# A change to a kernel

A Trainium2 kernel in raw Bass. Each change is traced through the code before it is run; then its result is given, and at the end why.

## The inputs

From the reference program:

~~~python
D_MODEL = 1024
BATCH = 1
SEQ = 512
DEPTH = 2
HEAD_DIM = 64
FOX_HEADS = 6
DIFF_HEADS = 4
DIFF_QK_DIM = 32
DIFF_V_DIM = 64
DSA_HEADS = 6
DSA_KV_DIM = 64
IDX_HEADS = 4
IDX_DIM = 64
DSA_TOPK = 256
ROPE_THETA = 500000.0
ROPE_FRACTION = 4
Q_BLOCK = 128
NORM_EPS = 1e-6
FFN_HIDDEN = -(-8 * D_MODEL // (3 * 256)) * 256
MIX_WIDTH = FOX_HEADS * HEAD_DIM + DIFF_HEADS * DIFF_V_DIM + DSA_HEADS * HEAD_DIM
SPLIT_SIZES = (
    FOX_HEADS * HEAD_DIM,
    FOX_HEADS * HEAD_DIM,
    FOX_HEADS * HEAD_DIM,
    FOX_HEADS,
    DIFF_HEADS * 2 * DIFF_QK_DIM,
    DIFF_HEADS * 2 * DIFF_QK_DIM,
    DIFF_HEADS * DIFF_V_DIM,
    DSA_HEADS * HEAD_DIM,
    DSA_KV_DIM,
    DSA_KV_DIM,
    IDX_HEADS * IDX_DIM,
    IDX_DIM,
    IDX_HEADS,
)
IN_WIDTH = sum(SPLIT_SIZES)
DEPTH_2 = 1
CHUNK = 64
LEFT_CHUNKS = 8
BAND = LEFT_CHUNKS + 1
ATTN_HEADS = 8
D_ATTN = ATTN_HEADS * HEAD_DIM
MAX_REL = 256
REL_FUTURE = CHUNK - 1
N_REL = REL_FUTURE + MAX_REL + 1
N_BRANCH = 2
def setup_inputs(seed=0):
    out = dict(first_inputs(seed))
    for name, value in second_inputs(seed + 1).items():
        if name != "x":
            out[name + "_2"] = value
    return out
def setup_inputs(seed=0):
    import zlib
    import numpy as np
    out = dict(_drawn_inputs(seed))
    spreads = {}
    factors = {'fox_qn': 5.565,
     'fox_kn': 5.888,
     'diff_qn': 3.655,
     'diff_kn': 3.068,
     'diff_subln': 3.412,
     'dsa_qn': 8.0,
     'dsa_kn': 5.714,
     'mix_norm_gain_2': 3.372,
     'b_gate_2': 5.967,
     'q_gain_2': 8.0,
     'k_gain_2': 8.0,
     'rel_bias_2': 3.531,
     'ssm_lambda_re_2': 64.0,
     'ssm_lambda_im_2': 3.157,
     'ssm_b_re_2': 3.153,
     'ssm_b_im_2': 3.804,
     'ssm_c_re_2': 3.437,
     'ssm_c_im_2': 3.564,
     'b_glu_2': 26.963,
     'group_bias_2': 35.522,
     'expert_bias_2': 36.451,
     'ffn_norm_gain_2': 5.537}
    for name, (base, spread) in spreads.items():
        noise = np.random.default_rng([zlib.crc32(name.encode()), seed]).standard_normal(out[name].shape)
        drawn = base * np.exp(spread * noise) if base else spread * noise
        out[name] = __import__('jax').numpy.asarray(drawn.astype(out[name].dtype))
    for name, factor in factors.items():
        out[name] = (out[name] * factor).astype(out[name].dtype)
    return out
~~~

## The kernel

This version passes the check below. Parts that the changes do not touch are left out, as marked.

~~~python
import math
from contextlib import ExitStack
import concourse.bass as bass
from concourse import mybir
F32 = mybir.dt.float32
F32R = mybir.dt.float32r
ALU = mybir.AluOpType
ACT = mybir.ActivationFunctionType
AX = mybir.AxisListType.X
P = 128
SEQ = 512
TB = SEQ // P
D = 1024
KD = D // P
# ... lines 15 to 20 left out
FOX = 6
DIFF = 4
DIFF_D = 32
DSA = 6
IDX = 4
# ... lines 26 to 28 left out
FQ, FK, FV, FF, DQ, DK, DV, SQ, SK, SV, IQ, IK, IW = (sum(SPLITS[:n]) for n in range(len(SPLITS)))
HID = 256
HB = HID // P
# ... lines 32 to 38 left out
GROUPS, GROUP, STATE = 32, 16, 64
# ... lines 40 to 66 left out
        self.nc, self.ctx = nc, ctx
    def sb(self, name, shape, dt=F32, ctx=None, side=None):
        return (ctx or self.ctx).enter_context(self.nc.sbuf_tensor(name + self.tag, shape, dt, side=side))
    def psum(self, name, shape, ctx):
        return ctx.enter_context(self.nc.psum_tensor(name + self.tag, shape, F32))
    def sem(self, name, ctx):
        s = ctx.enter_context(self.nc.semaphore(name + self.tag))
        self.to_clear.append(s)
        return s
# ... lines 76 to 107 left out
def transpose_split(core, name, src, hi, lo, tiles, gain=None, gain_dram=None, norm=False, ahead=None, rows=None):
    nc = core.nc
    with ExitStack() as st:
# ... lines 111 to 118 left out
        half = core.sb(f"{name}_half", [P, TB], ctx=st)
# ... lines 120 to 125 left out
        turned = core.sem(f"{name}_turned", st)
# ... lines 127 to 129 left out
        with nc.Block() as block:
# ... lines 131 to 138 left out
            if norm:
                @block.gpsimd
                def _(pool):
                    nc.gpsimd.memset(half[:], -0.5).then_inc(rooted, 1)
                    for t in range(TB):
                        pool.wait_ge(squared_dve if t % 2 else squared, t // 2 + 1)
                        s_t = ss[:, t:t + 1]
                        nc.gpsimd.tensor_scalar(s_t, s_t, 1.0 / D, NORM_EPS, ALU.mult, ALU.add).then_inc(rooted, 1)
                        pool.wait_ge(rooted, 2 * t + 2)
                        nc.gpsimd.tensor_tensor(rstd[:, t:t + 1], s_t, half[:, t:t + 1], ALU.pow).then_inc(rooted, 1)
            @block.scalar
            def _(act):
# ... lines 151 to 156 left out
                for k in range(tiles):
                    act.wait_ge(turned, k + 1)
# ... lines 159 to 191 left out
            def _(pe):
                def turn(k, t):
                    last = nc.tensor.transpose(banks[k % 4][:, t * P:(t + 1) * P], xs[:, t, k * P:(k + 1) * P], ident)
                    if t == TB - 1:
                        last.then_inc(turned, 1)
# ... lines 197 to 206 left out
class FirstChunks:
    def __init__(self, core, name, chunk_dram, ctx):
        self.core, self.dram = core, chunk_dram
# ... lines 210 to 212 left out
    def load(self, sp, c):
        sp.dma_start(self.core.raw[c][:], self.dram(c)).then_inc(self.loaded[c], 16)
# ... lines 215 to 221 left out
class NextNorm:
    def __init__(self, core, name, slots, gain_row, banks, ctx):
        self.core, self.slots, self.gain_row, self.banks = core, slots, gain_row, banks
        self.gain_in, self.squared, self.rooted, self.scaled, self.turned, self.hi_done, self.lo_done = (
            core.sem(f"{name}_{n}", ctx) for n in ("gain_in", "squared", "rooted", "scaled", "turned", "hi_done", "lo_done"))
    def load_gain(self, sp, gain_dram):
        sp.dma_start(self.gain_row, gain_dram).then_inc(self.gain_in, 16)
    def half(self, t, h):
        bank = self.banks[2 * (t % 2) + h][:].rearrange("p (k n) -> p k n", n=P)
        cut = (slice(None), slice(4 * h, 4 * h + 4), slice(t * P, (t + 1) * P))
        return bank, self.core.h_hi[cut], self.core.h_lo[cut]
    def square(self, act, t):
        if t >= 2:
            act.wait_ge(self.turned, 2 * (t - 1))
        self.core.nc.scalar.activation(self.slots[t % 2], self.core.x[:, t, :], ACT.Square,
                                       accum_out=self.core.norm_ss[:, t:t + 1]).then_inc(self.squared, 1)
    def root(self, pool, t):
        s_t = self.core.norm_ss[:, t:t + 1]
        pool.wait_ge(self.squared, t + 1)
        self.core.nc.gpsimd.tensor_scalar(s_t, s_t, 1.0 / D, NORM_EPS, ALU.mult, ALU.add).then_inc(self.rooted, 1)
# ... lines 242 to 250 left out
    def turn(self, pe, t):
# ... lines 252 to 254 left out
        for h in range(2):
# ... lines 256 to 259 left out
            last.then_inc(self.turned, 1)
    def hi(self, act, t):
        for h in range(2):
            bank, hi, _ = self.half(t, h)
            act.wait_ge(self.turned, 2 * t + h + 1)
# ... lines 265 to 270 left out
class RouteNorm(NextNorm):
# ... lines 272 to 283 left out
    def out(self, act, t):
        for h in range(2):
            act.wait_ge(self.turned, 2 * t + h + 1)
# ... lines 287 to 303 left out
def feed_forward(core, name, groups, w_gate, w_up, w_down, next_chunk, next_gain):
# ... lines 305 to 307 left out
    with ExitStack() as st:
# ... lines 309 to 331 left out
        norm = NextNorm(core, f"{name}_norm", [raw_d[:, n, :] for n in range(2)], gain_row[:],
                        [up_ps[m][b] for b in range(HB) for m in range(2)], st)
        first = FirstChunks(core, f"{name}_next", next_chunk, st)
        with nc.Block() as block:
# ... lines 336 to 453 left out
            def _(pe):
# ... lines 455 to 468 left out
                def down(g, s, turns={}):
                    pe.wait_ge(lo_done, 3 * g + 2)
                    pe.wait_ge(hid_lo_done, HB * g + HB)
                    for n in range(NT):
# ... lines 473 to 482 left out
                        for t in turns.get(n, ()):
# ... lines 484 to 492 left out
MIX_COLS = (IDX * HEAD, 2 * HEAD + HEAD + IDX + FOX, 256, 256, 256, 256, 256, 256, 256, 256, 256)
MIX_IN = len(MIX_COLS)
MIX_WIDTH = 256
MIX_OUT = 4
MIX_CHUNKS = MIX_IN + MIX_OUT
FOXW = HEAD + 2
IDX_W = (IDX + 2) * HEAD
IDX_ALL = IDX_W + IDX + FOX
PARTS = ((0, 3), (3, 6), (6, KD))
# ... lines 502 to 515 stand in the diff
LAST = STEPS + 4
TURN_AT = {45: 0, 46: 1, 48: 2, 55: 3, 65: 4, 68: 5, 77: 6, LAST: 7}
OUT_AT = {}
for _n in range(8 * MIX_OUT):
    OUT_AT.setdefault(47 + 3 * _n // 2 if _n < 8 * (MIX_OUT - 1) else LAST, []).append(_n)
MIX_AT = (50, 60)
def head_units(a):
    if a < DIF0:
        return 2 * a, 2 * a + 1, 0, FOXW
    if a < DSA0:
        g, m = divmod(a - DIF0, 4)
# ... lines 527 to 532 stand in the diff
    h_hi, h_lo, w_hi, w_lo, w_raw = core.h_hi, core.h_lo, core.w_hi, core.w_lo, core.raw
    old = core.used_sems()
    HK = KD // 2
    HALF = MIX_WIDTH * KD // 2
    BLK = range(1, TB)
    with ExitStack() as st:
        fqk = core.sb("fox_qk", [P, TB, 2 * FOX, FOXW], ctx=st)
        dqk = core.sb("diff_qk", [P, TB, 4 * DIFF * DIFF_D], ctx=st)
# ... lines 541 to 548 stand in the diff
        half = core.sb("mix_half", [P, TB * 16], ctx=st)
        rope_a = core.sb("rope_a", [P, 2 * TB * (IDX + 1) * ROPE64], ctx=st)
        iw = core.sb("topk_iw", [P, TB, IDX], ctx=st)
        z, e, lf = (core.sb(f"forget_{n}", [P, TB, FOX], ctx=st) for n in "zel")
        work = core.sb("topk_work", [P, sum((i + 1) * P for i in BLK)], ctx=st)
        best = core.sb("topk_best", [P, TB, 8], ctx=st)
        prob = [core.sb(f"prob{i}", [P, (i + 1) * P], ctx=st) for i in range(TB)]
# ... lines 556 to 565 left out
        s_ps = [core.psum(f"s_ps{b}", [P, SEQ], st) for b in range(3)]
# ... lines 567 to 570 left out
        idx = o_flat[:, 0:TB * IDX_ALL].rearrange("p (t d) -> p t d", t=TB)
        iq_t = [o_flat[:, TB * IDX_ALL + n * SEQ:TB * IDX_ALL + (n + 1) * SEQ] for n in range(2)]
        ik_t = o_flat[:, TB * IDX_ALL + 2 * SEQ:TB * IDX_ALL + 3 * SEQ]
        relu = prob_t
        od = dqk[:].rearrange("p t (m d) -> p t m d", d=HEAD)
        o_hi, o_lo = h_hi, h_lo
        offs = {i: sum((b + 1) * P for b in range(1, i)) for i in BLK}
# ... lines 578 to 583 stand in the diff
        norm = NextNorm(core, "n2", [sqk[:].rearrange("p t d -> p (t d)")[:, n * D:(n + 1) * D] for n in range(2)],
                        fqk[:].rearrange("p t h d -> p (t h d)")[:, 0:D], [s_ps[0], s_ps[1], s_ps[2], t_ps[0]], st)
        hi_done, lo_done = sem("w_hi_done"), sem("w_lo_done")
        summed, evicted = sem("summed"), sem("evicted")
        squared, sq_summed, rooted, normed = sem("squared"), sem("sq_summed"), sem("rooted"), sem("normed")
        idx_ready, idx_turned, idx_out = sem("idx_ready"), sem("idx_turned"), sem("idx_out")
        idx_scored, relued, weighed = sem("idx_scored"), sem("relued"), sem("weighed")
        masked, found, taken = sem("masked"), sem("found"), sem("taken")
        zed, logged, lf_done, c_sum, c_done, ones = (sem(n) for n in ("zed", "logged", "lf_done", "c_sum", "c_done", "ones"))
        unit_turned, unit_out, unit_hi, unit_lo = (sem(n) for n in ("unit_turned", "unit_out", "unit_hi", "unit_lo"))
        scored, maxed, exped, turned = sem("scored"), sem("maxed"), sem("exped"), sem("turned")
        pt_dve, pt_act, valued, stored, inverted = (sem(n) for n in ("pt_dve", "pt_act", "valued", "stored", "inverted"))
        dotted, lam_exped, mixed, sub_squared, sub_meaned, sub_rooted, sub_done = (
# ... lines 597 to 602 stand in the diff
            order += [("unit", UNIT_AT[n])] if n in UNIT_AT else []
            order += [("ot", TURN_AT[n])] if n in TURN_AT else []
            order += [("dense", TB * c + t) for c, t, part in DENSE.get(n, ()) if part == 0]
            order += [("out", m) for m in OUT_AT.get(n, ())]
        place = {key: n for n, key in enumerate(order)}
        def bank(kind, i):
# ... lines 609 to 615 left out
        def dve_copies(n):
            return sum(1 for m in range(n) if m % TB < 2)
        def group(p):
            c = NORMED[p]
            if c < 5:
                a, b = ((0, 2), (2, FOX), (FOX, FOX + 4), (FOX + 4, 2 * FOX))[c - 1]
                return fqk[:, :, a:b, 0:HEAD], b - a, HEAD
            if c < 9:
# ... lines 624 to 629 stand in the diff
            @block.sync
            def _(sp):
# ... lines 632 to 643 stand in the diff
                sp.wait_ge(w_loaded[(MIX_CHUNKS + 1) % 2], 16 * ((MIX_CHUNKS + 1) // 2))
            @block.gpsimd
            def _(pool):
                def split_lo(c, h):
                    s = c % 2
                    pool.wait_ge(hi_done, split(c, h))
                    for q in range(2):
                        cols = slice(h * HALF + q * HALF // 2, h * HALF + (q + 1) * HALF // 2)
                        nc.gpsimd.tensor_tensor(w_lo[s][:, cols], w_raw[s][:, cols], w_hi[s][:, cols].bitcast(F32),
                                                ALU.subtract).then_inc(lo_done, 1)
                def norm_root(p):
                    _, heads, d = group(p)
                    r = root[p][:, 0:TB * heads]
                    pool.wait_ge(sq_summed, p + 1)
                    nc.gpsimd.tensor_scalar(r, r, 1.0 / d, NORM_EPS, ALU.mult, ALU.add).then_inc(rooted, 1)
# ... lines 659 to 669 stand in the diff
                                            ALU.subtract).then_inc(unit_lo, 1)
                nc.gpsimd.memset(half[:], -0.5).then_inc(ones, 1)
                nc.gpsimd.memset(fqk[:, :, 0:FOX, HEAD + 1:HEAD + 2], 1.0).then_inc(ones, 1)
                nc.gpsimd.memset(fqk[:, :, FOX:2 * FOX, HEAD:HEAD + 1], 1.0).then_inc(ones, 1)
                pool.wait_ge(ones, 1)
                for h in range(2):
# ... lines 676 to 686 left out
                for n in range(LAST + 1):
                    for p, c in enumerate(NORMED):
                        if SQUARE_AT.get(n - 1) == p:
                            norm_root(p)
                    if n in UNIT_AT:
                        unit(UNIT_AT[n])
                    if n - 1 in MIX_AT:
                        m = MIX_AT.index(n - 1)
                        pool.wait_ge(sub_meaned, m + 1)
                        nc.gpsimd.tensor_tensor(sub[m][:], sub[m][:], half[:, 0:2 * TB], ALU.pow).then_inc(sub_rooted, 1)
                    for c in SPLIT_AT:
                        if 0 <= n - SPLIT_AT[c] < 2:
                            split_lo(c, n - SPLIT_AT[c])
# ... lines 700 to 702 left out
            def _(act):
                def split_hi(c, h):
                    s = c % 2
                    cols = slice(h * HALF, (h + 1) * HALF)
# ... lines 707 to 710 left out
                    nc.scalar.copy(w_hi[s][:, cols], w_raw[s][:, cols]).then_inc(hi_done, 1)
                def heads_out(c, t, b, col, count):
                    src = b[:, col:col + count * HEAD].rearrange("p (h d) -> p h d", d=HEAD)
                    if c < 5 and not (c == 4 and col):
                        h0 = {1: 0, 2: 2, 3: FOX, 4: FOX + 4}[c]
                        return nc.scalar.copy(fqk[:, t, h0:h0 + count, 0:HEAD], src)
                    h0 = {4: 0, 5: 2, 8: FOX, 10: FOX + DIFF}[c]
                    return nc.scalar.copy(val[:, t, h0:h0 + count, :], src)
# ... lines 719 to 747 left out
                def unit_out_of(u):
                    r = unit_rows(u)
                    col = u % 2 if u < 16 else 5 if u == 18 else 4
                    col += 2 if 12 <= u < 16 else 0
                    act.wait_ge(unit_turned, u + 1)
                    if u == 0:
                        act.wait_ge(par_in, 48)
                    if u >= 2:
                        act.wait_ge(unit_lo, u - 1)
                    nc.scalar.activation(unit_in[u % 2][0:r, :], bank("unit", u)[0:r, :], ACT.Copy,
                                         scale=core.gain_t[0:r, col:col + 1]).then_inc(unit_out, 1)
                def relu_of(i):
                    for h in range(IDX):
# ... lines 761 to 764 left out
                        nc.scalar.activation(relu[m % 2][:, 0:(i + 1) * P], s_ps[m % 3][:, 0:(i + 1) * P], ACT.Relu,
                                             scale=HEAD ** -0.5).then_inc(relued, 1)
                def exp(n):
                    a, i = divmod(n, TB)
                    act.wait_ge(maxed, n + 1)
                    if a:
                        act.wait_ge(turned, n - TB + 1)
                    if a >= 2:
                        act.wait_ge(stored, a - 1)
                    nc.scalar.activation(prob[i][:], s_ps[n % 3][:, 0:(i + 1) * P], ACT.Exp, bias=neg_max[:, i:i + 1],
                                         scale=-1.0, accum_out=row_sum[a % 2][:, i:i + 1]).then_inc(exped, 1)
                def copy_pt(n):
                    width = (n % TB + 1) * P
                    act.wait_ge(turned, n + 1)
                    act.wait_ge(valued, n - 1)
                    nc.scalar.copy(prob_t[n % 2][:, 0:width], t_ps[n % 2][:, 0:width]).then_inc(pt_act, 1)
# ... lines 781 to 799 left out
                for m, dst in enumerate((iq_t[0], iq_t[1], ik_t)):
                    act.wait_ge(idx_turned, m + 1)
                    nc.scalar.copy(dst, bank("idx", m)[:]).then_inc(idx_out, 1)
# ... lines 803 to 814 left out
                for n in range(LAST + 1):
# ... lines 816 to 846 left out
            def _(dve):
# ... lines 848 to 871 left out
                def normalise(p, part):
                    v, heads, d = group(p)
                    turned = NORMED[p] >= 6
# ... lines 875 to 916 left out
                def score_max(n):
# ... lines 918 to 922 left out
                    dve.wait_ge(scored, n + 1)
# ... lines 924 to 927 left out
                def copy_pt(n):
                    width = (n % TB + 1) * P
                    dve.wait_ge(turned, n + 1)
                    if n >= 2:
                        dve.wait_ge(valued, n - 1)
                    nc.vector.tensor_copy(prob_t[n % 2][:, 0:width], t_ps[n % 2][:, 0:width]).then_inc(pt_dve, 1)
                def store(a):
# ... lines 935 to 937 left out
                    if a < DIF0:
                        dst = o[:, :, a * HEAD:(a + 1) * HEAD]
                    elif a < DSA0:
                        dst = od[:, :, a - DIF0, :]
                    else:
                        dst = o[:, :, (a - DIFF) * HEAD:(a - DIFF + 1) * HEAD]
# ... lines 944 to 956 left out
                fb = par[:, PAR["fox_fb"]:PAR["fox_fb"] + FOX].unsqueeze(1)
                nc.vector.tensor_tensor(z[:], idx[:, :, IDX_W + IDX:IDX_ALL], bcast(fb, [P, TB, FOX]), ALU.add).then_inc(zed, 1)
# ... lines 959 to 971 left out
                c_of = o_ps[:, 0:TB * FOX].rearrange("p (t h) -> p t h", t=TB).unsqueeze(3)
                nc.vector.tensor_scalar(fqk[:, :, 0:FOX, HEAD:HEAD + 1], c_of, HEAD ** 0.5, None, ALU.mult).then_inc(c_done, 1)
                nc.vector.tensor_scalar(fqk[:, :, FOX:2 * FOX, HEAD + 1:HEAD + 2], c_of, -HEAD ** 0.5, None, ALU.mult).then_inc(c_done, 1)
# ... lines 975 to 987 left out
                for n in range(LAST + 1):
# ... lines 989 to 1010 left out
                    if n in MIX_AT:
                        m = MIX_AT.index(n)
                        dve.wait_ge(stored, DIF0 + 4 * m + 4)
# ... lines 1014 to 1022 left out
                    if n - 3 in MIX_AT:
# ... lines 1024 to 1028 left out
                        c0 = (FOX + 2 * m) * HEAD
                        dst = o[:, :, c0:c0 + 2 * HEAD].rearrange("p t (m d) -> p t m d", d=HEAD)
                        nc.vector.tensor_tensor(dst, even, bcast(sub_gain[:].unsqueeze(1).unsqueeze(1), [P, TB, 2, HEAD]),
                                                ALU.mult).then_inc(sub_done, 1)
                    for m in OUT_AT.get(n, ()):
# ... lines 1034 to 1037 left out
                        if n == LAST and m % 8 == 3:
                            norm.scale(dve, 0)
                        if n == LAST and m % 8 == 5:
# ... lines 1041 to 1048 left out
            def _(pe):
# ... lines 1050 to 1054 left out
                def dense(c, t, part):
                    m, s, cols = TB * c + t, c % 2, MIX_COLS[c]
# ... lines 1057 to 1060 left out
                    for k in range(*PARTS[part]):
                        if c and t == 0 and k % HK == 0:
                            pe.wait_ge(lo_done, 2 * split(c, k // HK))
                        for n, (aw, ww) in enumerate(((h_hi, w_k[0]), (h_lo, w_k[0]), (h_hi, w_k[1]))):
                            last = nc.tensor.matmul(b[:, 0:cols], aw[:, k, t * P:(t + 1) * P], ww[:, k, 0:cols],
# ... lines 1066 to 1068 left out
                def turn_idx(m):
                    b = claim("idx", m)
                    for t in range(TB):
                        cols = slice(t * P, (t + 1) * P)
                        last = nc.tensor.transpose(b[:, cols], idx[:, t, m * P:(m + 1) * P], ident)
                    last.then_inc(idx_turned, 1)
                def turn_unit(u):
                    if u < 2 * FOX:
# ... lines 1077 to 1084 left out
                    for t in range(TB):
                        cols = slice(t * P, (t + 1) * P)
                        if u < 2 * FOX:
                            last = nc.tensor.transpose(b[0:FOXW, cols], fqk[:, t, u // 2 + FOX * (u % 2), :], ident)
                        elif u < 16:
                            c0 = 256 * (u % 2) + P * ((u - 12) // 2)
                            last = nc.tensor.transpose(b[:, cols], dqk[:, t, c0:c0 + P], ident)
                        else:
                            c0 = P * {16: 0, 17: 1, 18: 3, 19: 2}[u]
                            last = nc.tensor.transpose(b[:, cols], sqk[:, t, c0:c0 + P], ident)
                    last.then_inc(unit_turned, 1)
                def score_idx(i):
                    for h in range(IDX):
                        m, r = IDX * (i - 1) + h, slice(HEAD * (h % 2), HEAD * (h % 2 + 1))
                        if m >= 3:
                            pe.wait_ge(relued, m - 2)
                        nc.tensor.matmul(s_ps[m % 3][:, 0:(i + 1) * P], iq_t[h // 2][r, i * P:(i + 1) * P],
                                         ik_t[r, 0:(i + 1) * P], start=True, stop=True).then_inc(idx_scored, 1)
# ... lines 1103 to 1116 stand in the diff
                    if n >= 2:
                        copies = dve_copies(n - 1)
                        if (n - 2) % TB < 2:
                            pe.wait_ge(pt_dve, copies)
                        else:
                            pe.wait_ge(pt_act, n - 1 - copies)
                    for b in range(i + 1):
                        last = nc.tensor.transpose(t_ps[n % 2][:, b * P:(b + 1) * P], prob[i][:, b * P:(b + 1) * P], ident)
                    last.then_inc(turned, 1)
                def value(n):
# ... lines 1127 to 1132 left out
                    if i == 0:
                        if a:
                            pe.wait_ge(stored, a)
                        pe.wait_ge(evicted, TB * (1 + (4 if a < 2 else 5 if a < DIF0 else 8 if a < DSA0 else 10)))
                    v = a if a < DIF0 else FOX + (a - DIF0) // 2 if a < DSA0 else FOX + DIFF
# ... lines 1138 to 1141 left out
                def turn_out(k):
                    b = claim("ot", k)
                    if FOX <= 2 * k < FOX + DIFF:
                        pe.wait_ge(sub_done, k - FOX // 2 + 1)
                    else:
                        pe.wait_ge(stored, 2 * k + 2 if 2 * k < FOX else 2 * k + 2 + DIFF)
# ... lines 1148 to 1150 left out
                def out(m):
# ... lines 1152 to 1158 left out
                    for k in range(2):
                        for n, (aw, ww) in enumerate(((o_hi, w_k[0]), (o_lo, w_k[0]), (o_hi, w_k[1]))):
# ... lines 1161 to 1168 left out
                for t in range(TB):
                    for b in range(t + 1):
                        m = C_TRI if b == t else C_ONE
                        last = nc.tensor.matmul(o_ps[:, t * FOX:(t + 1) * FOX], const[:, m:m + P], lf[:, b, :],
# ... lines 1173 to 1191 left out
                for n in range(LAST + 1):
# ... lines 1193 to 1196 left out
                    if n in UNIT_AT:
                        turn_unit(UNIT_AT[n])
                    if n in TURN_AT:
                        turn_out(TURN_AT[n])
                    for c, t, part in DENSE.get(n, ()):
                        dense(c, t, part)
                    for m in OUT_AT.get(n, ()):
                        out(m)
                        if n == LAST and m % 8 == 5:
# ... lines 1206 to 1210 left out
def first_block(core, w, layer):
    with ExitStack() as lay:
        with ExitStack() as mix:
# ... lines 1214 to 1216 left out
            mixer(core, w, layer)
        feed_forward(core, "ffn", FFN_GROUPS, lambda g: w["w_gate"][layer, g], lambda g: w["w_up"][layer, g],
                     lambda g: w["w_down"][layer, g], lambda c: w["w_next"][layer, c], w["gain_next"][layer].partition_broadcast(P))
G_BIAS, PAR2_COLS = 0, ROUTES
F_GATE, F_GLU, F_D, FEATURE_COLS = 0, 2 * D // P, 2 * D // P + SQT, 2 * D // P + 2 * SQT
# ... lines 1222 to 1228 left out
W2_U, W2_Q, W2_K, W2_V, W2_G, W2_GLU, W2_A, W2_S, W2_OUT = (
    (0, 1), (2, 3), (4, 5), (6, 7), tuple(range(8, 16)), (16,), (17, 18), (19, 20), (21, 22, 23, 24))
# ... lines 1231 to 1234 left out
NC = SEQ // CH
# ... lines 1236 to 1246 left out
def second_mixer(core, w, last):
# ... lines 1248 to 1251 left out
    HALF = W2_COLS * KD // 2
    with ExitStack() as st:
# ... lines 1254 to 1257 left out
        half = core.sb("half2", [P, TB * 4], ctx=st)
# ... lines 1259 to 1285 left out
        fill, s_ps, t_ps, o_ps = banks[0:2], banks[2:5], banks[5:7], banks[7]
# ... lines 1287 to 1309 left out
        u_hi = [u[:, 0:SEQ] for u in units]
        u_lo = [u[:, SEQ:2 * SEQ] for u in units]
# ... lines 1312 to 1328 left out
        def sem(name):
            return core.sem(f"two_{name}", st)
# ... lines 1331 to 1345 left out
        unit_turned, unit_out, unit_hi, unit_lo = (sem(n) for n in ("unit_turned", "unit_out", "unit_hi", "unit_lo"))
        bias_done, scored, maxed, exped, turned = (sem(n) for n in ("bias_done", "scored", "maxed", "exped", "turned"))
# ... lines 1348 to 1352 left out
        norm = RouteNorm(core, "m2", [gate1a[:, n * D:(n + 1) * D] for n in range(2)], rel_bias[:, 0:D], banks[2:6],
                         [glu_in[:].rearrange("p f n -> p (f n)")[:, n * D:(n + 1) * D].rearrange("p (k n) -> p k n", k=KD) for n in range(2)],
                         banks[6], route_in, st)
# ... lines 1356 to 1388 left out
        with nc.Block() as block:
            @block.sync
            def _(sp):
                def load(c):
                    if c >= 3:
                        sp.wait_ge(lo_done, split(c - 2, 1))
                    sp.dma_start(w_raw[c % 2][:], w["w_two"][c]).then_inc(w_loaded[c % 2], 16)
                sp.dma_start(lam[:], w["lambda2"]).then_inc(rates_in, 16)
                for n in range(2):
                    sp.dma_start(step[n * STATE:(n + 1) * STATE, :],
                                 w["log_step2"][n].partition_broadcast(STATE)).then_inc(rates_in, 16)
# ... lines 1400 to 1406 left out
                def zero_rows(first, last):
                    for b in range(first, min(last, BLOCKS)):
                        sp.dma_start(core.moe_in[b * P:(b + 1) * P, :], w["zero"].partition_broadcast(P)).then_inc(emptied, 16)
                load(2)
                sp.dma_start(norm.weights[:].rearrange("p k n -> p (k n)"), w["w_route2"]).then_inc(norm.weights_in, 16)
                sp.dma_start(par2[:], w["params2"].partition_broadcast(P)).then_inc(par_in, 16)
# ... lines 1413 to 1430 left out
                for i in range(CH):
                    rows = slice(i * GROUP, (i + 1) * GROUP)
                    sp.dma_start(within[rows], core.spread.rearrange("(g c) n -> c g n", c=GROUP)[:, :, i * GROUP:i * GROUP + P]).then_inc(within_in, 16)
# ... lines 1434 to 1455 left out
                for t in range(TB):
                    for c in range(2):
                        sp.dma_start(x_old[t][c], core.x_save[:, t * D + c * 512:t * D + (c + 1) * 512]).then_inc(x_back, 16)
# ... lines 1459 to 1469 left out
            def _(pool):
                def split_lo(c, h):
                    s = c % 2
                    cols = slice(h * HALF, (h + 1) * HALF)
# ... lines 1474 to 1476 left out
                def norm_root(p):
# ... lines 1478 to 1480 left out
                    nc.gpsimd.tensor_tensor(root[p][:], root[p][:], half[:], ALU.pow).then_inc(rooted, 1)
                def unit(u):
# ... lines 1483 to 1487 left out
                    if u >= 4:
                        pool.wait_ge(scored, 2 * TB * ((u - 4) // 2 + 1))
                    s = u % 4
                    nc.gpsimd.tensor_copy(u_hi[s], unit_in[u % 2]).then_inc(unit_hi, 1)
                    pool.wait_ge(unit_hi, u + 1)
                    nc.gpsimd.tensor_tensor(u_lo[s], unit_in[u % 2], u_hi[s].bitcast(F32), ALU.subtract).then_inc(unit_lo, 1)
# ... lines 1494 to 1497 left out
                nc.gpsimd.memset(half[:], -0.5).then_inc(ready, 1)
# ... lines 1499 to 1546 left out
            def _(act):
                def split_hi(c, h):
                    s = c % 2
                    cols = slice(h * HALF, (h + 1) * HALF)
# ... lines 1551 to 1554 left out
                    nc.scalar.copy(w_hi[s][:, cols], w_raw[s][:, cols]).then_inc(hi_done, 1)
# ... lines 1556 to 1583 left out
                def evict_unit(u):
                    act.wait_ge(unit_turned, u + 1)
                    if u >= 2:
                        act.wait_ge(unit_lo, u - 1)
# ... lines 1588 to 1592 left out
                def exp(n):
                    a, i = divmod(n, TB)
                    act.wait_ge(maxed, n + 1)
                    if a:
                        act.wait_ge(turned, n - TB + 1)
# ... lines 1598 to 1601 left out
                def copy_pt(n):
                    width = (n % TB + 1) * P
                    act.wait_ge(turned, n + 1)
                    act.wait_ge(valued, n - 1)
                    nc.scalar.copy(prob_t[n % 2][:, 0:width], t_ps[n % 2][:, 0:width]).then_inc(pt_act, 1)
# ... lines 1607 to 1623 left out
                for n in range(2):
                    rows = slice(n * STATE, (n + 1) * STATE)
                    nc.scalar.copy(b_diag[rows, :, :, n * GROUP:(n + 1) * GROUP].rearrange("p m i c -> p (m i) c"),
                                   bb[rows].rearrange("p m i c -> p (m i) c")).then_inc(b_out, 1)
# ... lines 1628 to 1677 left out
                for n in range(REL_LAST + 1):
# ... lines 1679 to 1689 left out
                    if Z_SPLIT_AT <= n < Z_SPLIT_AT + 2:
                        for k in (0, 1) if n == Z_SPLIT_AT else (2, 3):
                            act.wait_ge(gelued, SQT)
                            act.wait_ge(unit_turned, HEADS2)
# ... lines 1694 to 1740 left out
            def _(dve):
# ... lines 1742 to 1765 left out
                def score_max(n):
# ... lines 1767 to 1770 left out
                    dve.wait_ge(scored, n + 1)
# ... lines 1772 to 1775 left out
                def copy_pt(n):
                    width = (n % TB + 1) * P
                    dve.wait_ge(turned, n + 1)
                    if n >= 2:
                        dve.wait_ge(valued, n - 1)
                    nc.vector.tensor_copy(prob_t[n % 2][:, 0:width], t_ps[n % 2][:, 0:width]).then_inc(pt_dve, 1)
# ... lines 1782 to 1907 left out
                for h, cols in enumerate(half_cols):
# ... lines 1909 to 1912 left out
                    nc.vector.tensor_tensor(part[3][:, cols], re, sin_f[:, cols], ALU.mult).then_inc(mixed, 1)
# ... lines 1914 to 1916 left out
                for m in range(2):
                    for i in range(ST):
                        cols = slice(i * NC, (i + 1) * NC)
# ... lines 1920 to 1988 left out
            def _(pe):
# ... lines 1990 to 2046 left out
                def inputs():
                    pe.wait_ge(in_out, 2 * SQT)
                    pe.wait_ge(u_in, 16 * CH)
                    for i in range(ST):
                        for m in range(2):
                            for n in range(2):
                                rows = slice(n * STATE, (n + 1) * STATE)
# ... lines 2054 to 2065 left out
                def outputs(h):
                    if h == 0:
                        pe.wait_ge(turned_back, 2)
                    for i in range(8 * h, 8 * h + 8):
                        for m in range(2):
                            for n in range(2):
                                rows = slice(n * STATE, (n + 1) * STATE)
# ... lines 2073 to 2075 left out
                def turn_unit(u):
# ... lines 2077 to 2080 left out
                    last.then_inc(unit_turned, 1)
                def score(n):
                    a, i = divmod(n, TB)
                    qs, ks = a // 2 * 2 % 4, (a // 2 * 2 + 1) % 4
                    width, cols, rows = (i + 1) * P, slice(i * P, (i + 1) * P), slice(HEAD * (a % 2), HEAD * (a % 2 + 1))
                    if i == 0:
                        pe.wait_ge(unit_lo, a // 2 * 2 + 2)
# ... lines 2088 to 2090 left out
                    nc.tensor.matmul(s, u_hi[qs][rows, cols], u_lo[ks][rows, 0:width], start=False, stop=True).then_inc(scored, 1)
                def turn_probs(n):
# ... lines 2093 to 2101 left out
                    last.then_inc(turned, 1)
# ... lines 2103 to 2176 left out
class ExpertWeights:
    def __init__(self, core, w, ctx):
        self.w = w
        self.core, self.ctx = core, ctx
# ... lines 2181 to 2185 left out
    def load_gu(self, sp, e, s, h):
        k0, k1 = h * KD // 2, (h + 1) * KD // 2
        src = self.w["w_e_gu2"][e].rearrange("p (k n) -> p k n", k=KD)[:, k0:k1, :]
        sp.dma_start(self.gu[s][:, k0:k1, :], src).then_inc(self.gu_in[s][h], 16)
    def load_down(self, sp, e, s):
        src = self.w["w_e_down2"][e].rearrange("p (k n) -> p k n", k=HB)
        sp.dma_start(self.down[s][:], src).then_inc(self.down_in[s], 16)
# ... lines 2193 to 2203 left out
def route(core, w, rows, w_moe, four, one, slot, slot_f, count, spill_of, old):
    nc = core.nc
    with ExitStack() as st:
# ... lines 2207 to 2225 left out
        with nc.Block() as block:
            @block.sync
            def _(sp):
                sp.dma_start(rows[:], core.h_save.rearrange("(t p) d -> p t d", p=P)).then_inc(rows_in, 16)
                sp.dma_start(count[:], w["count"].partition_broadcast(P)).then_inc(count_in, 16)
# ... lines 2231 to 2309 left out
def experts(core, w_moe, rows, slot, slot_f, count, spill_of, four, one, share):
    nc = core.nc
    HK, HD = KD // 2, D // 2
    with ExitStack() as st:
# ... lines 2314 to 2355 left out
        with nc.Block() as block:
            @block.gpsimd
            def _(pool):
                for t in range(TB):
                    for n in range(CHOSEN):
                        nc.gpsimd.indirect_dma_start(
                            out=core.moe_in[:, :], out_offset=bass.IndirectOffsetOnAxis(ap=slot[:, n, t:t + 1], axis=0),
                            in_=rows[:, t, :], in_offset=None).then_inc(scattered, 16)
# ... lines 2364 to 2455 left out
            def _(dve):
# ... lines 2457 to 2513 left out
                def y_half(b):
# ... lines 2515 to 2519 left out
                    nc.vector.tensor_copy(y[s][:, HD:D], down_ps[1][:]).then_inc(y_dve, 1)
# ... lines 2521 to 2648 left out
def second_block(core, w, out, pers):
    nc = core.nc
    x = core.x
    with ExitStack() as b:
# ... lines 2653 to 2655 left out
        rows = core.sb("moe_rows", [P, TB, D], ctx=b)
# ... lines 2657 to 2670 left out
        core = Core(nc, ctx)
        core.x = core.sb("x", [P, TB, D])
        core.const = core.sb("const", [P, C_COLS])
        core.par2 = core.sb("par2", [P, PAR2_COLS])
        core.feature2 = core.sb("feature2", [P, FEATURE_COLS])
        core.logit = core.sb("route_logit", [P, TB, ROUTES])
        core.h_save = nc.dram_tensor("h_save", [SEQ, D], F32, kind="Internal").ap()
        core.norm_ss, core.norm_rstd, core.norm_half = (core.sb(f"norm_{n}", [P, TB]) for n in ("ss", "rstd", "half"))
        core.moe_in = nc.dram_tensor("moe_in", [SLOTS, D], F32, kind="Internal").ap()
        core.x_save = nc.dram_tensor("x_save", [P, TB * D], F32, kind="Internal").ap()
        core.u_save = nc.dram_tensor("u_save", [SSM, SEQ], F32, kind="Internal").ap()
        core.y_save = nc.dram_tensor("y_save", [SSM, SEQ], F32, kind="Internal").ap()
        core.spread = nc.dram_tensor("spread", [SSM, SPREAD], F32, kind="Internal").ap()
        core.moe_out = nc.dram_tensor("moe_out", [SLOTS, D], F32, kind="Internal").ap()
        pers = ctx.enter_context(ExitStack())
        core.h_hi, core.h_lo = (core.sb(f"h_{n}", [P, KD, SEQ], F32R, ctx=pers) for n in ("hi", "lo"))
        core.w_hi, core.w_lo = ([core.sb(f"w_{n}{s}", [P, KD * MIX_WIDTH], F32R, ctx=pers) for s in range(2)] for n in ("hi", "lo"))
        core.raw = [core.sb(f"w_raw{s}", [P, KD * MIX_WIDTH], ctx=pers) for s in range(2)]
        load_and_norm(core, w)
        for layer in range(DEPTH):
            core.tag = f"_{layer}"
            first_block(core, w, layer)
        core.tag = ""
# ... lines 2694 to 2703 left out
        norm = NextNorm(core, "n1", [s[:] for s in slots], gain_row[:], [core.psum(f"n1_ps{b}", [P, SEQ], st) for b in range(4)], st)
# ... lines 2705 to 2769 left out
def kernel(**inputs):
# ... lines 2771 to 2780 left out
    def rows(m, groups):
# ... lines 2782 to 2788 left out
    cols = [(IQ, 256), (FQ, 128, IK, 64, IW, IDX, FF, FOX), (FQ + 128, 256), (FK, 256), (FK + 256, 128, FV, 128), (FV + 128, 256),
# ... lines 2790 to 2845 left out
~~~

## The check

Each version is built for the chip and then run in the instruction-level simulator with its race detector on. The run must end, and the outputs must be finite and agree with the reference within bounds. A version can fail by a data race, a semaphore race, a deadlock, NaN or inf, wrong values, a read of memory that it has not written, or a refusal by the build. The simulator fills memory that was never written with NaN and refuses most reads of bytes that still belong to an earlier tile.

## Change 1, to the kernel above

~~~diff
--- before.py
+++ after.py
@@ -502,14 +502,14 @@
 HEADS = FOX + 2 * DIFF + DSA
 STEPS = HEADS * TB
 DIF0, DSA0 = FOX, FOX + 2 * DIFF
-UNIT_SLOTS = 6
+UNIT_SLOT = tuple(u % 4 for u in range(12)) + (4, 5, 0, 1, 2, 3, 0, 1)
 UNITS = 2 * FOX + 4 + 4
 TOP_EARLY = 3
 NORMED = (1, 2, 3, 4, 6, 7, 9, 10)
 DENSE = {}
 for _n, _x in enumerate((c, t, part) for c in range(5, MIX_IN) for t in range(TB) for part in range(len(PARTS))):
     DENSE.setdefault(_n * 5 // 12 if _n < 36 else 15 + (_n - 36) * 5 // 6, []).append(_x)
-UNIT_AT = {0: 4, 1: 5, 5: 6, 6: 7, 9: 8, 10: 9, 13: 10, 14: 11, 21: 12, 22: 13, 27: 14, 28: 15, 41: 16, 42: 17, 50: 18, 51: 19}
+UNIT_AT = {4: 4, 5: 5, 8: 6, 9: 7, 12: 8, 13: 9, 16: 10, 17: 11, 18: 12, 21: 13, 26: 14, 27: 15, 41: 16, 42: 17, 50: 18, 51: 19}
 SPLIT_AT = {6: 0, 7: 5, 8: 10, 9: 15, 10: 25, 11: 36, 12: 45, 13: 60, 14: 72, MIX_CHUNKS: 83}
 SQUARE_AT = {0: 3, 10: 4, 15: 5, 35: 6, 44: 7}
 SEARCH_AT = {_n: _j for _j, _n in enumerate(_m for _m in range(44) if _m % TB < 2 or _m in (22, 26, 30, 34))}
@@ -527,6 +527,12 @@
         return 2 * FOX + 2 * g, 2 * FOX + 2 * g + 1, DIFF_D * m, DIFF_D * (m + 1)
     p, m = divmod(a - DSA0, 2)
     return (16, 17, 19)[p], 18, HEAD * m, HEAD * (m + 1)
+def stack_step(e):
+    a = DIF0 + e
+    turned = max(n for n, u in UNIT_AT.items() if u in (head_units(a) if a < DSA0 else head_units(a)[:1]))
+    return max(turned + 1, TB * (a - 1) if e >= 2 else 0)
+def stack_parts(e):
+    return 8 if e < 2 * DIFF else 2
 def mixer(core, w, layer):
     nc = core.nc
     par, const, x = core.par, core.const, core.x
@@ -541,8 +547,9 @@
         sqk = core.sb("dsa_qk", [P, TB, (DSA + 2) * HEAD], ctx=st)
         val = core.sb("values", [P, TB, FOX + DIFF + 1, HEAD], ctx=st)
         o_flat = core.sb("mix_out", [P, TB * D], ctx=st)
-        u_hi = [core.sb(f"unit_hi{s}", [P, SEQ], F32R, ctx=st) for s in range(UNIT_SLOTS)]
-        u_lo = [core.sb(f"unit_lo{s}", [P, SEQ], F32R, ctx=st) for s in range(UNIT_SLOTS)]
+        u_hi = [core.sb(f"unit_hi{s}", [P, SEQ], F32R, ctx=st) for s in range(4)]
+        u_lo = [core.sb(f"unit_lo{s}", [P, SEQ], F32R, ctx=st) for s in range(4)]
+        stack = [core.sb(f"stack{s}", [P, SEQ], F32R, ctx=st) for s in range(4)]
         unit_in = [core.sb(f"unit_in{s}", [P, SEQ], ctx=st) for s in range(2)]
         squares = core.sb("mix_squares", [P, TB * MIX_WIDTH], ctx=st)
         root = [core.sb(f"mix_root{p}", [P, TB * 8], ctx=st) for p in range(len(NORMED))]
@@ -578,6 +585,8 @@
         top = {i: work[:, offs[i]:offs[i] + (i + 1) * P] for i in BLK}
         ident = const[:, C_ID:C_ID + P]
         rope = const[:, C_ROPE:C_ROPE + TB * ROPE_COLS].rearrange("p (t c) -> p t c", t=TB)
+        spent = fqk[:].rearrange("p t h d -> p (t h d)")[:, D:D + 4 * SEQ].bitcast(F32R).rearrange("p (s n) -> p s n", n=SEQ)
+        u_hi, u_lo = ([v_[:] for v_ in u_m] + [spent[:, 2 * m + s, :] for s in range(2)] for m, u_m in enumerate((u_hi, u_lo)))
         def sem(name):
             return core.sem(f"mix_{name}", st)
         par_in, w_loaded = sem("par_in"), [sem("w_in0"), sem("w_in1")]
@@ -597,6 +606,7 @@
             sem(n) for n in ("dotted", "lam_exped", "mixed", "sub_squared", "sub_meaned", "sub_rooted", "sub_done"))
         ot_turned, ot_hi, ot_lo = sem("ot_turned"), sem("ot_hi"), sem("ot_lo")
         out_summed, added, chain = sem("out_summed"), sem("added"), sem("chain")
+        stacked = [sem("stacked0"), sem("stacked1")]
         order = [("dense", n) for n in range(3 * TB)] + [("idx", n) for n in range(3)]
         order += [("dense", n) for n in range(3 * TB, 5 * TB - 1)] + [("unit", 0), ("unit", 1), ("dense", 5 * TB - 1), ("unit", 2), ("unit", 3)]
         for n in range(LAST + 1):
@@ -624,6 +634,8 @@
                 return dqk[:, :, (c - 6) * 256:(c - 5) * 256].rearrange("p t (h d) -> p t h d", d=DIFF_D), 8, DIFF_D
             a, b = ((0, 4), (4, DSA + 1))[c - 9]
             return sqk[:, :, a * HEAD:b * HEAD].rearrange("p t (h d) -> p t h d", d=HEAD), b - a, HEAD
+        def stacks_in(e):
+            return stacked[e % 2], 16 * sum(stack_parts(d) for d in range(e % 2, e + 1, 2))
         def unit_rows(u):
             return FOXW if u < 2 * FOX else P
         with nc.Block() as block:
@@ -632,12 +644,38 @@
                 sp.dma_start(par[:], w["params"][layer].partition_broadcast(P)).then_inc(par_in, 16)
                 sp.dma_start(core.lam_init[:], w["lam"][layer].partition_broadcast(P)).then_inc(par_in, 16)
                 sp.dma_start(core.gain_t[:], w["gain_t"][layer]).then_inc(par_in, 16)
-                for c in range(2, MIX_CHUNKS):
+                def load(c):
                     if c >= 3:
                         sp.wait_ge(lo_done, 2 * split(c - 2, 1))
                     sp.dma_start(w_raw[c % 2][:], w["w_mix"][layer, c]).then_inc(w_loaded[c % 2], 16)
-                sp.wait_ge(unit_turned, 2 * FOX)
-                norm.load_gain(sp, w["ffn_norm"][layer].partition_broadcast(P))
+                def copy_rows(e, dst, half, src, rows):
+                    to = slice(half * (rows.stop - rows.start), (half + 1) * (rows.stop - rows.start))
+                    sp.dma_start(dst[to, :].bitcast(F32), src[rows, :].bitcast(F32)).then_inc(stacked[e % 2], 16)
+                def stack_rows(e):
+                    qu, ku, r0, r1 = head_units(DIF0 + e)
+                    q, k = UNIT_SLOT[qu], UNIT_SLOT[ku]
+                    sp.wait_ge(unit_lo, max(qu, ku) + 1 if e < 2 * DIFF else qu + 1)
+                    if e >= 2:
+                        sp.wait_ge(scored, TB * (DIF0 + e - 1))
+                    if e < 2 * DIFF:
+                        for half, (q_m, k_m) in enumerate(((u_hi, u_hi), (u_lo, u_hi), (u_hi, u_lo), (u_lo, u_lo))):
+                            copy_rows(e, stack[2 * (e % 2)], half, q_m[q], slice(r0, r1))
+                            copy_rows(e, stack[2 * (e % 2) + 1], half, k_m[k], slice(r0, r1))
+                    else:
+                        for half, q_m in enumerate((u_hi, u_lo)):
+                            copy_rows(e, stack[2 * (e % 2)], half, q_m[q], slice(r0, r1))
+                for c in range(2, 8):
+                    load(c)
+                for n in range(LAST + 1):
+                    if UNIT_AT.get(n - 1) == 2 * FOX - 1:
+                        sp.wait_ge(unit_turned, 2 * FOX)
+                        norm.load_gain(sp, w["ffn_norm"][layer].partition_broadcast(P))
+                    for e in range(2 * DIFF + DSA):
+                        if stack_step(e) == n:
+                            stack_rows(e)
+                    for c in range(8, MIX_CHUNKS):
+                        if SPLIT_AT[c - 2] + 2 == n:
+                            load(c)
                 for c, part in ((MIX_CHUNKS, "w_gate"), (MIX_CHUNKS + 1, "w_up")):
                     sp.wait_ge(lo_done, 2 * split(c - 2, 1))
                     sp.dma_start(w_raw[c % 2][:], w[part][layer, 0]).then_inc(w_loaded[c % 2], 16)
@@ -659,11 +697,16 @@
                     pool.wait_ge(rooted, 2 * p + 1)
                     nc.gpsimd.tensor_tensor(r, r, half[:, 0:TB * heads], ALU.pow).then_inc(rooted, 1)
                 def unit(u):
-                    r, s = unit_rows(u), u % UNIT_SLOTS
+                    r, s = unit_rows(u), UNIT_SLOT[u]
                     pool.wait_ge(unit_out, u + 1)
-                    if u >= UNIT_SLOTS:
-                        user = max(a for a in range(HEADS) if u - UNIT_SLOTS in head_units(a)[:2])
-                        pool.wait_ge(scored, TB * (user + 1))
+                    if s in UNIT_SLOT[:u]:
+                        held = max(v_ for v_ in range(u) if UNIT_SLOT[v_] == s)
+                        user = max(a for a in range(HEADS) if held in head_units(a)[:2])
+                        if held < 2 * FOX:
+                            pool.wait_ge(scored, TB * (user + 1))
+                        else:
+                            pool.wait_ge(*stacks_in(user - DIF0 - 1))
+                            pool.wait_ge(*stacks_in(user - DIF0))
                     nc.gpsimd.tensor_copy(u_hi[s][0:r, :], unit_in[u % 2][0:r, :]).then_inc(unit_hi, 1)
                     pool.wait_ge(unit_hi, u + 1)
                     nc.gpsimd.tensor_tensor(u_lo[s][0:r, :], unit_in[u % 2][0:r, :], u_hi[s][0:r, :].bitcast(F32),
@@ -1103,14 +1146,27 @@
                 def score(n):
                     a, i = divmod(n, TB)
                     qu, ku, r0, r1 = head_units(a)
+                    width, rows, cols = (i + 1) * P, slice(r0, r1), slice(i * P, (i + 1) * P)
+                    s = s_ps[n % 3][:, 0:width]
+                    if a < DIF0:
+                        if i == 0:
+                            pe.wait_ge(unit_lo, max(qu, ku) + 1)
+                        q, k = UNIT_SLOT[qu], UNIT_SLOT[ku]
+                        nc.tensor.matmul(s, u_hi[q][rows, cols], u_hi[k][rows, 0:width], start=True, stop=False)
+                        nc.tensor.matmul(s, u_lo[q][rows, cols], u_hi[k][rows, 0:width], start=False, stop=False)
+                        nc.tensor.matmul(s, u_hi[q][rows, cols], u_lo[k][rows, 0:width], start=False, stop=True).then_inc(scored, 1)
+                        return
+                    q_s, k_s = stack[2 * ((a - DIF0) % 2)], stack[2 * ((a - DIF0) % 2) + 1]
                     if i == 0:
-                        pe.wait_ge(unit_lo, max(qu, ku) + 1)
-                    q, k, width = qu % UNIT_SLOTS, ku % UNIT_SLOTS, (i + 1) * P
-                    rows, cols = slice(r0, r1), slice(i * P, (i + 1) * P)
-                    s = s_ps[n % 3][:, 0:width]
-                    nc.tensor.matmul(s, u_hi[q][rows, cols], u_hi[k][rows, 0:width], start=True, stop=False)
-                    nc.tensor.matmul(s, u_lo[q][rows, cols], u_hi[k][rows, 0:width], start=False, stop=False)
-                    nc.tensor.matmul(s, u_hi[q][rows, cols], u_lo[k][rows, 0:width], start=False, stop=True).then_inc(scored, 1)
+                        pe.wait_ge(*stacks_in(a - DIF0))
+                    if a < DSA0:
+                        nc.tensor.matmul(s, q_s[:, cols], k_s[:, 0:width], start=True, stop=True).then_inc(scored, 1)
+                    else:
+                        if i == 0:
+                            pe.wait_ge(unit_lo, max(qu, ku) + 1)
+                        k = UNIT_SLOT[ku]
+                        nc.tensor.matmul(s, q_s[:, cols], u_hi[k][:, 0:width], start=True, stop=False)
+                        nc.tensor.matmul(s, q_s[:, cols], u_lo[k][:, 0:width], start=False, stop=True).then_inc(scored, 1)
                 def turn_probs(n):
                     i = n % TB
                     pe.wait_ge(exped, n + 1)
~~~

### Trace

1. The hunks in order.
- Constants: `UNIT_SLOTS` becomes `UNIT_SLOT` (0-3 three times, then 4, 5, 0, 1, 2, 3, 0, 1), and `UNIT_AT` is retimed.
- `stack_step` and `stack_parts` are new.
- Buffers: `u_hi` and `u_lo` go from six tiles each to four. Four `stack` tiles [128, 512] F32R are added.
- `spent` views `fqk` columns 1024 to 3072 as slots 4 and 5.
- Two semaphores `stacked` and the helper `stacks_in` are added.
- SP: the loads are interleaved with stacking copies, and the gain load moves.
- Pool: `unit` takes new slots and new reuse waits.
- PE: `score` uses the stacks from head 6 on.

2. Space and bounds. Each tile is 2 KiB per partition. Four unit tiles leave and four stacks arrive, so growth is zero. `fqk` holds 4*12*66 = 3168 elements per partition and `spent` ends at 3072. The gain row is `[:, 0:D]`, columns 0 to 1023, disjoint from `spent`. `u_hi` takes `spent` rows 0 and 1, and `u_lo` takes rows 2 and 3.

3. May Pool write `spent` while `fqk` is still being read? The first write is unit 12. `pool.wait_ge(unit_out, u + 1)` needs 13, ACT's copy needs `unit_turned` 13, and PE turned units 0 to 11 (the `fqk` readers) earlier. The Trainium skill (TensorE page) says matmuls start and complete in program order, so count 13 covers them. Closed. The gain load at SP position 18 keeps its wait for 12.

4. Slot reuse on Pool. Unit 4 takes slot 0: held 0, user head 0, wait `scored` 4. Unit 6: held 2, head 1, wait 8 at step 8. Unit 10: held 6, head 3, wait 16 at step 16. Unit 14: held 8, head 4, wait 20. Units 16 and 17: held 10 and 11, head 5, wait 24. Units 12 and 13 are first users.
Unit 18 finds held 14 and user head 13, so it waits for `stacks_in(6)` and `stacks_in(7)`. These are cumulative on both parities, 4*8*16 = 512 each, covering copies e=4 to 7 that read units 14 and 15. PE no longer reads those units directly. Unit 19 over unit 15 has the same cover.

5. Does PE wait for a unit not yet turned? Head 2 starts at score 8 and its unit 5 is turned at step 5. Units 7, 9 and 11 at 9, 13 and 17 precede scores 12, 16 and 20 by three. The score call is left out. The old table turned unit 13 at 22 before score 24, a gap of two, and that version ran; unit 13 now has three. Unit 12 needs group p=4, squared at 10, now turned at 18. Unit 13 needs p=5, squared at 15, turned at 21, a gap of six, which equals that of p=6 (35, 41) and p=7 (44, 50). The lines for these waits are left out, but the gaps are no tighter than retained ones. The `order` list is rebuilt from `UNIT_AT`, so bank places follow.

6. SP order by hand. `stack_step` gives 22, 22, 28, 32, 36, 40, 44, 48 for e=0 to 7, and 52, 56, 60, 64, 68, 72 for e=8 to 13. Loads 8 to 14 fall at 2, 7, 12, 17, 27, 38 and 47. Is a load delayed into a cycle?
- Load 12 follows e=0 and 1, which wait `unit_lo` 14 (Pool step 21); its split is at 45.
- Load 13 follows e=4, which waits `scored` 36; its split is at 60.
- Load 14 follows e=6 (`scored` 44) and waits for split 12 at 45 and 46; its split is at 72.
- Copy e=7 waits `scored` 48 and feeds head 13 at score 52.
- Pool's unit 18 at step 50 waits for e=7, which depends on Pool only up to step 46.
- The final loads 15 and 16 follow e=13 (`scored` 72), and split 15 is at 83.
Every edge points backward, so no cycle appears.

7. Copies against Pool writes and PE reads. Copy e waits `unit_lo` max(qu, ku)+1, and Pool increments `unit_lo` only after `unit_hi` of the same unit, so both sources exist. For e=8, qu=16 gives 17. The destination was last read by head a-2, and `scored` TB*(a-1) counts its last matmul: for e=2, a=8, wait 28, heads 0 to 6 done. For e=12, a=18, wait 68, heads 0 to 16 done. Closed.

8. Can a `stacked` wait be met by the wrong increments? The DMA page of the Trainium skill warns about DMAs sharing one semaphore when an intermediate value is awaited. Here PE waits for full sums: e=0 128, e=2 256, e=6 512, e=8 544, e=12 608. Copy e+2 is issued only after `scored` of head e's last matmul, which itself followed the full count for e. Later increments cannot fill an earlier sum, and Pool's 512 is reached on each parity before the next copy on that parity, e=8 or e=9, starts.

9. Arithmetic for the differential heads. Rows are 32 each: q is hi, lo, hi, lo and k is hi, hi, lo, lo. The 128-row contraction is all four products, adding only lo*lo to the old three. Eight copies match `stack_parts` 8, and all 128 rows are written before the first read.

10. Arithmetic for the sparse heads. q is hi in rows 0:64 and lo in 64:128, while k is `u_hi[k][:, 0:width]` over all 128 rows of unit 18. Does unit 18 hold the same key in both halves? Its source is `sqk` columns 384 to 511, and the old code scored m=0 with rows 0:64 and m=1 with rows 64:128 of this unit for the one shared key. The halves must therefore carry the same key, which `unit_rows` = 128 and column 5 of `gain_t` cover. PE waits `unit_lo` 19, or 20 with unit 19. Two copies match `stack_parts` 2; `stack[1]` and `stack[3]` are not read.

11. Legality. Both sides of each copy are bitcast to F32. The skill's DMA page says an F32R destination with an F32R source casts, which only GpSimd may issue; the views avoid that. F32R matmuls then read bytes that a plain-F32 DMA moved. The bytes were already produced as F32R, so values hold; whether the builder wants an F32R writer, the Trainium skill does not say. The name `half` in the SP functions is local and does not touch Pool's `half`. `od` stores still trail: head 6 writes `dqk` 0:64, and units 14 and 15 read 128:256 and 384:512 at 26 and 27, before head 8's store.

12. Weighing. No read precedes its writer and no cycle was found. The riskiest new access is unit 18 overwriting slot 0 under outstanding copies, closed by `pool.wait_ge(*stacks_in(user - DIF0 - 1))` and its neighbour. What remains is the builder's view of F32R operands filled by DMA, and the left-out step lines. The forecast is a pass.

Verdict before the run: it passes the check (chance of passing: 77 in 100).

### Result

The version passed the check. It also gave the right result on a Trainium2 chip.

## Why change 1 passed

A near version deadlocked:

~~~text
DeadlockException: Deadlock detected!
simulate(): machine quiescent with 22 timeline(s) still parked — deadlock:
  core 0 I-1587: parked on SemWait { wait: SyncWait { sync_type: semaphore, id: 154, ant_name: Some("mix_scored_0"), wait_mode: sem_ge_imm, wait_value: Some(13), wait_reg: None }, receive_overhead_ns: 7 }
  core 0 I-219: parked on SemWait { wait: SyncWait { sync_type: semaphore, id: 150, ant_name: Some("mix_unit_turned_0"), wait_mode: sem_ge_imm, wait_value: Some(12), wait_reg: None }, receive_overhead_ns: 0 }
[cut]
~~~

From that version to this one:

~~~diff
--- before.py
+++ after.py
@@ -667,7 +667,8 @@
                 for c in range(2, 8):
                     load(c)
-                sp.wait_ge(unit_turned, 2 * FOX)
-                norm.load_gain(sp, w["ffn_norm"][layer].partition_broadcast(P))
                 for n in range(LAST + 1):
+                    if UNIT_AT.get(n - 1) == 2 * FOX - 1:
+                        sp.wait_ge(unit_turned, 2 * FOX)
+                        norm.load_gain(sp, w["ffn_norm"][layer].partition_broadcast(P))
                     for e in range(2 * DIFF + DSA):
                         if stack_step(e) == n:
~~~

The easiest place to break was SP's queue, where weight loads now share program order with late waits. `UNIT_AT` moves unit 11 from step 14 to step 17. Chunk 8 is split from step 10 and chunk 9 from step 15, so their loads must come before anything that waits for unit 11. `if UNIT_AT.get(n - 1) == 2 * FOX - 1:` holds only at n = 18. Loads 8 to 11, at 2, 7, 12 and 17, are therefore issued before `sp.wait_ge(unit_turned, 2 * FOX)`.

The near version waits for 12 directly after loads 2 to 7. Its message shows a `mix_unit_turned_0` wait for 12, which fits SP's gain wait. ACT's `unit_out_of(11)` waits for the same value and the message does not name the engine, but only SP's wait moves between the two versions. SP never issues load 8, so split 8 cannot run. Pool's `split_lo` then stops at step 10, before units 8 to 11. PE's `dense` of chunk 8, at step 15, waits for that split's `lo_done`, so PE cannot reach the turn of unit 11 at step 17. The parked `mix_scored_0` wait for 13 matches `dve.wait_ge(scored, n + 1)` at n = 12, likely because ACT is also held at split 8; its step loop is not printed.

The old kernel issued every mixer load, up to chunk 14, before the gain wait. The deciding rule comes from the code and the message: a queue stopped at a wait does not issue what follows it.

The trace in hindsight. The forecast was right. Step 6 decided most of it: its load positions 2, 7, 12, 17, 27, 38, 47 and its `stack_step` values recount correctly. The slot waits of step 4 and the sums of step 8 (128, 256, 512, 544, 608) also agree. Steps 3 and 6 place the gain wait at 18 and the loads around it, but neither tests whether that wait could hold up loads 8 to 11, the danger the near run exposed. Step 5 rested on left-out score and wait lines. Step 11's doubt about F32R operands filled by a plain DMA is settled for the build by the pass, and the chip run also gave the right result.

To carry over. When loads on one queue are interleaved with later waits, list each wait with the step that satisfies it and check that every load that step needs is issued earlier on that queue.
